# A change to a kernel

A Trainium2 kernel in raw Bass. Each change is traced through the code before it is run; then its result is given, and at the end why.

## The inputs

From the reference program:

~~~python
D_MODEL = 1024
BATCH = 1
SEQ = 256
DEPTH = 2
DEC_BATCH = 1
DEC_SEQ = 512
PAST_LEN = 128
GRID_W = 64
N_MEM = 256
BLOCK = 128
EPS = 1e-6
ROPE_THETA = 10000.0
NEG_INF = -1e30
A_HEADS = 8
A_KV_HEADS = 2
A_HEAD_DIM = 64
A_GROUP = A_HEADS // A_KV_HEADS
A_Q = A_HEADS * A_HEAD_DIM
A_KV = A_KV_HEADS * A_HEAD_DIM
B_HEADS = 8
B_Q_RANK = 384
B_KV_RANK = 256
B_NOPE = 64
B_ROPE = 32
B_V = 64
B_QK = B_NOPE + B_ROPE
C_HEADS = 8
C_KV_HEADS = 2
C_HEAD_DIM = 64
C_GROUP = C_HEADS // C_KV_HEADS
C_WINDOW = 128
C_Q = C_HEADS * C_HEAD_DIM
C_KV = C_KV_HEADS * C_HEAD_DIM
X_HEADS = 4
X_HEAD_DIM = 64
X_Q = X_HEADS * X_HEAD_DIM
N_BRANCH = 4
N_EXPERTS = 16
EC_FACTOR = 2
D_EXPERT = 1024
A_WIDTH = A_Q + 2 * A_KV
B_WIDTH = B_Q_RANK + B_KV_RANK + B_ROPE
C_WIDTH = C_Q + 2 * C_KV
X_WIDTH = X_Q
IN_A = 0
IN_B = IN_A + A_WIDTH
IN_C = IN_B + B_WIDTH
IN_X = IN_C + C_WIDTH
IN_G = IN_X + X_WIDTH
IN_WIDTH = IN_G + N_BRANCH * D_MODEL
BR_A = 0
BR_B = BR_A + A_Q
BR_X = BR_C + C_Q
~~~

The reference program's inputs, by name, type and shape:

~~~text
x_prompt: float32 [1, 256, 1024]
x_sample: float32 [1, 512, 1024]
mem_prompt: float32 [1, 256, 1024]
mem_sample: float32 [1, 256, 1024]
norm1_g: float32 [2, 1024]
w_in: float32 [2, 1024, 6560]
a_q_norm: float32 [2, 64]
a_k_norm: float32 [2, 64]
b_q_a_norm: float32 [2, 384]
b_w_q_b: float32 [2, 384, 768]
b_kv_a_norm: float32 [2, 256]
b_w_kv_b: float32 [2, 256, 1024]
b_q_norm: float32 [2, 96]
b_k_norm: float32 [2, 96]
c_q_norm: float32 [2, 64]
c_k_norm: float32 [2, 64]
c_sink: float32 [2, 8]
x_q_norm: float32 [2, 64]
x_k_norm: float32 [2, 64]
mem_norm_g: float32 [2, 1024]
w_mem_kv: float32 [2, 1024, 512]
w_branch: float32 [2, 1792, 1024]
w_out: float32 [2, 1024, 1024]
norm2_g: float32 [2, 1024]
w_router: float32 [2, 1024, 16]
w_gate_up: float32 [2, 16, 1024, 2048]
w_down: float32 [2, 16, 1024, 1024]
~~~

## The kernel

This version passes the check below. Parts that the changes do not touch are left out, as marked.

~~~python
from contextlib import ExitStack
import concourse.bass as bass
from concourse import mybir
F32 = mybir.dt.float32
F32R = mybir.dt.float32r
U32 = mybir.dt.uint32
ALU = mybir.AluOpType
ACT = mybir.ActivationFunctionType
AX = mybir.AxisListType
P = 128
DEPTH = 2
D = 1024
KD = D // P
SEQS = [(0, 2), (2, 4)]
# ... lines 15 to 23 left out
CAP = sum(CAPS)
# ... lines 25 to 30 left out
NGATE = 16
# ... lines 32 to 40 left out
MWEIGHTS = 7
# ... lines 42 to 46 left out
class Signal:
    def __init__(self, sem, n, unit=1, lead=LEAD):
        self.sem, self.n, self.unit, self.lead = sem, n, unit, lead
    def start(self, eng):
        if self.lead:
            eng.sem_inc(self.sem, self.lead * self.unit)
    def at(self, layer, k):
        return (layer * self.n + k + 1 + self.lead) * self.unit
class Branch:
# ... lines 56 to 64 left out
    def hs(self, u):
        return sum(last for *_, last in self.units[:u])
    def last_prep(self, it):
        return self.prep0 + (it + 1) * self.nprep - 1
    def nkt(self, s):
        return 2 if self.name == "X" else SEQS[s][1]
# ... lines 71 to 77 left out
    def key_tile(self, s):
        return 2 * s if self.name == "X" else SEQS[s][0]
# ... lines 80 to 93 left out
BR = {
# ... lines 95 to 97 left out
    "X": Branch("X", 1, 4, HD, 144, 48, 12, 66, 8),
# ... lines 99 to 102 left out
def gate_plan(slots):
    cost = [n + 32 for _, _, n in GPARTS for _ in range(3 * KD)]
    steps = [(i, m) for i in range(4) for m in range(3 * KD)]
    plan, done, spent = [[] for _ in range(slots)], {}, 0
# ... lines 107 to 125 left out
PER = {"A": 12, "B": 12, "C": 8, "X": 12}
FRONT = {"A": 5, "B": 0, "C": 5, "X": 7}
FIRST = {"A": 1, "B": 1, "C": 2, "X": 1}
HI_AT = {12: (1, 3, 5, 7), 8: (0, 2, 3, 5)}
LO_AT = {12: (2, 4, 6, 8), 8: (1, 3, 4, 6)}
def gate_of(name, it):
    return {"A": 2 * it, "B": 4 + it, "C": 8 + 3 * it, "X": 14}[name]
# ... lines 133 to 137 left out
def build(nc, x_in, mem_in, w, gains, tables, y_prompt, y_sample):
    ctx = ExitStack()
    with ctx:
        def sb(name, shape, dt=F32):
            return ctx.enter_context(nc.sbuf_tensor(name, shape, dt))
        signals = []
        def sig(name, n, unit=1, lead=LEAD):
            s = Signal(ctx.enter_context(nc.semaphore(name)), n, unit, lead)
            signals.append(s)
            return s
# ... lines 148 to 339 left out
        def m_weight(w):
            raw, hi = w % 2, 2 + w % 2
            k = 2 if w == MWEIGHTS - 1 else 4
            return tuple(t.rearrange("p (k n) -> p k n", k=k) for t in (mw_raw[:, raw, :], mw_r[:, hi, :], mw_r[:, raw, :]))
        def o_parts(b):
            return ((o_raw0, o_hi0, o_lo0), (o_raw1, o_hi1, o_lo1), (o_raw0, o_hi0, o_lo0), (oX, oX_hi, oX_lo))[b]
        O_PART0 = (0, 4, 10, 8)
# ... lines 347 to 373 left out
        bank = [ctx.enter_context(nc.psum_tensor(f"bank{i}", [P, 512], F32)) for i in range(8)]
        def row_bank(i, h):
            return bank[(0 if i < MT + 2 else 4) + 2 * (i % 2) + h]
        def row_turned_to(i, hi):
            if i < MT:
                return (memT_hi if hi else memT_lo), slice(i * P, (i + 1) * P)
            return (hT_hi if hi else hT_lo), slice((i - MT) * P, (i - MT + 1) * P)
# ... lines 381 to 390 left out
        passed = {e: ctx.enter_context(nc.semaphore(f"passed_{e}")) for e in ("act", "pool", "pe", "dve", "sp")}
# ... lines 392 to 420 left out
        bc_root = sig("bc_root", 1)
        bc_done = sig("bc_done", 1)
        pq_done = sig("pq_done", NPREP)
        prep_t = sig("prep_t", 74)
        prep_ev = sig("prep_ev", 74)
        prep_lo = sig("prep_lo", 32)
        x_twice = sig("x_twice", 1)
        bw_in = [dma_sig(f"bw_in{i}", 4) for i in range(2)]
        bp_mm = sig("bp_mm", 24)
        bp_ev = sig("bp_ev", 24)
        sc_mm = sig("sc_mm", 168)
        sc_max = sig("sc_max", 168)
        c_bias = sig("c_bias", 48)
        p_exp = sig("p_exp", 168)
        p_rec = sig("p_rec", 168)
        p_norm = sig("p_norm", 168)
        p_turn = sig("p_turn", 168)
        p_ev = sig("p_ev", 168)
        p_lo = sig("p_lo", 168)
        v_hi = sig("v_hi", 9)
        v_lo = sig("v_lo", 9)
        pv_mm = sig("pv_mm", 56)
        o_half = sig("o_half", 56)
        o_ev = sig("o_ev", 56)
        o_out = dma_sig("o_out", 12)
        o_in = [dma_sig(f"o_in{i}", 1) for i in range(3)]
        fg_mm = sig("fg_mm", 4 * NGATE)
# ... lines 448 to 456 stand in the diff
        br_mm = sig("br_mm", 64)
        br_ev = sig("br_ev", 64)
        acc_made = sig("acc_made", 20)
        acc_own = sig("acc_own", 4)
        mt_hi = sig("mt_hi", KD)
        mt_lo = sig("mt_lo", KD)
        wo_in = [dma_sig(f"wo_in{i}", 1) for i in range(4)]
        wo_hi_made = sig("wo_hi_made", 4)
        wo_lo_made = sig("wo_lo_made", 4)
        x_in2 = dma_sig("x_in2", 1)
        out_mm = sig("out_mm", 12)
        out_ev = sig("out_ev", 12)
        r2_root = sig("r2_root", 6)
        xg_made = sig("xg_made", 12)
        r2_inv = sig("r2_inv", 6)
        r2_normed = sig("r2_normed", 5)
        h_last = sig("h_last", 1)
        x_out = dma_sig("x_out", 5)
        x_last = sig("x_last", 1, 16, 0)
        h_out = [dma_sig(f"h_out{i}", 3) for i in range(2)]
        r2_turn = sig("r2_turn", 12)
        r2_ev = sig("r2_ev", 12)
        rl_mm = sig("rl_mm", 6)
        rl_max = sig("rl_max", 6)
        rl_exp = sig("rl_exp", 6)
        rl_aff = sig("rl_aff", 6)
        aff_t = sig("aff_t", 2)
# ... lines 484 to 507 left out
        def z_part(j, hi):
            if j in (3, 4):
                return (z_hi if hi else z_lo)[:, j - 3, :]
            if j == 7:
                return z_hi[:, 0 if hi else 1, :]
            return (whi if hi else wlo)[:, j % 2, :]
        def z_columns(g, k, hi):
            j = next(j for j, (n, k0, k1) in Z_PIECES.items() if n == g and k0 <= k < k1)
            i, width = k - Z_PIECES[j][1], Z_COLS[g][1]
            return z_part(j, hi)[:, i * width:(i + 1) * width]
# ... lines 518 to 538 left out
        def v_raw(br, it):
            if br.name == "B":
                return VS[:].rearrange("p t (h c) -> p t h c", h=2)
            if br.name == "X":
                return mkv[:, :, 4 * HD:8 * HD].rearrange("p t (h c) -> p t h c", h=4)
            return Z[:, 2, :, (2 + it) * HD:(3 + it) * HD]
        def o_of(br, h, s):
            t0, nt = SEQS[s]
            r, c = slice(h % 2 * HD, (h % 2 + 1) * HD), slice(t0 * P, (t0 + nt) * P)
            if br.name == "X":
# ... lines 549 to 552 left out
        def v_parts(br):
            return {"B": VLB, "X": VLX}[br.name] if br.name in "BX" else VL2
        def v_index(br, it):
            return {"A": 0, "B": 2, "C": 6, "X": 8}[br.name] + it
# ... lines 557 to 575 left out
        def _(sp):
# ... lines 577 to 607 left out
            for l in range(DEPTH):
# ... lines 609 to 690 left out
                sp.sem_inc(passed["sp"], 1)
                sp.wait_ge(prep_t.sem, prep_t.at(l, BR["X"].last_prep(0)))
                def load_o(b):
                    sp.dma_start(o_parts(b)[0][:], o_rows[4 * b * P:4 * (b + 1) * P, :].rearrange("(k p) n -> p k n", p=P))\
                      .then_inc(o_in[b].sem, 16)
                def load_branch(w):
                    src = kpn(lay(w_branch, l))
                    src = src[:, 4 * (w // 2):4 * (w // 2) + 4, w % 2 * 512:(w % 2 + 1) * 512] if w < 6 else src[:, 12:14, :]
                    sp.dma_start(m_weight(w)[0], src).then_inc(mw_in[w % 2].sem, 16)
# ... lines 700 to 716 left out
                for i in range(2):
                    sp.wait_ge(fg_out[i].sem, fg_out[i].at(l, 2 * NGATE - 1))
                    sp.sem_inc(passed["sp"], 1)
# ... lines 720 to 724 left out
                for p in range(6):
                    sp.wait_ge(br_mm.sem, br_mm.at(l, 8 * p + 7))
                    if p + 2 < MWEIGHTS:
# ... lines 728 to 757 left out
                for i, t in enumerate(TILES):
                    if i == NT - 1:
                        sp.wait_ge(out_mm.sem, out_mm.at(l, 11))
                        for n in range(3):
                            load_half_m(n, 0, m_in_half[n])
                        load_pair_m(l * NE, 3)
                        continue
                    sp.wait_ge(r2_normed.sem, r2_normed.at(l, i))
                    sp.dma_start(x_rows(l, t), X2[:, t, :]).then_inc(x_out.sem, 16)
                    sp.dma_start(h_rows[t * P:(t + 1) * P, :], H2[:, i % 2, :]).then_inc(h_out[i % 2].sem, 16)
                sp.wait_ge(xs_in.sem, xs_in.at(l, 0))
                for n in range(3):
                    load_half_m(n, 1, m_in_pair[n])
                for i in range(4):
                    load_down(l * NE, i)
                with sp.Fori(0, NE - 1) as e:
                    m_loads(e)
            sp.wait_ge(x_out.sem, x_out.at(DEPTH - 1, 4))
            sp.wait_ge(x_last.sem, x_last.at(DEPTH - 1, 0))
            sp.wait_ge(y_done.sem, y_done.at(DEPTH - 1, NE - 1))
        @block.gpsimd
        def _(pool):
            start_signals(pool, 0)
            pool.memset(ones[:], 1.0)
            pool.memset(eps_t[:], EPS)
            pool.drain()
            pool.affine_select(out=ident[:], in_=ones[:], compare_op=ALU.is_equal, fill=0.0, base=0,
                               pattern=[[-1, P]], channel_multiplier=1).then_inc(s_cst, 1)
# ... lines 786 to 791 stand in the diff
                    pool.wait_ge(p_rec.sem, p_rec.at(l, br.unit0 + it * nu + u))
                    pool.sem_inc(passed["pool"], 1)
# ... lines 794 to 799 stand in the diff
                        norm_p(l, BR[name], it)
                        if name == "C" and it == 0:
                            for t in range(MT):
                                ins = pool.tensor_copy(KX[:, t, :, :].rearrange("p h (c d) -> p h c d", c=2),
                                                       mkv[:, t, 0:4 * HD].rearrange("p (h d) -> p h d", h=4)
                                                       .unsqueeze(2).to_broadcast([P, 4, 2, HD]))
                            ins.then_inc(x_twice.sem, 1)
                norm_p(l, BR["X"], 0)
                for i in [*range(16), 16, 18, 20, 22]:
                    c = i % 8
                    pool.wait_ge(br_ev.sem, br_ev.at(l, 17 + 2 * i))
                    pool.tensor_tensor(mT[:, c, :], mT[:, c, :], gp[:, i % 2, :], ALU.add).then_inc(acc_made.sem, 1)
                def gather(e, col):
                    pool.tensor_copy(ig[:], idxT[:, bass.ds(col, 1)]).then_inc(ig_ok.sem, 1)
                    pool.wait_ge(ig_ok.sem, ig_ok.at(l, e - 1))
                    pool.sem_inc(passed["pool"], 1)
                    pool.indirect_dma_start(XS[:], None, h_rows[:, :], bass.IndirectOffsetOnAxis(ap=ig[:], axis=0))\
                        .then_inc(xs_in.sem, 16)
                pool.wait_ge(gn2_in.sem, gn2_in.at(l, 0))
                pool.sem_inc(passed["pool"], 1)
                for g in POOL_ROWS:
                    i, cols = g // 2, slice(g % 2 * 512, g % 2 * 512 + 512)
                    pool.wait_ge(h_out[i % 2].sem, h_out[i % 2].at(l, i // 2 - 1))
                    pool.sem_inc(passed["pool"], 1)
                    pool.wait_ge(out_ev.sem, out_ev.at(l, g))
                    pool.tensor_tensor(H2[:, i % 2, cols], X2[:, TILES[i], cols], g_n2[:, cols], ALU.mult).then_inc(xg_made.sem, 1)
                pool.wait_ge(out_ev.sem, out_ev.at(l, 2 * NT - 1))
                pool.dma_start(x_rows(l, TILES[NT - 1]), X2[:, TILES[NT - 1], :]).then_inc(x_last.sem, 16)
                pool.wait_ge(r2_turn.sem, r2_turn.at(l, 2 * NT - 1))
                pool.sem_inc(passed["pool"], 1)
                pool.wait_ge(r2_inv.sem, r2_inv.at(l, NT - 1))
                pool.sem_inc(passed["pool"], 1)
                i = (NT - 1) % 2
                pool.tensor_scalar(H2[:, i, :], H2[:, i, :], row_rt[:, i:i + 1], 1.0, ALU.mult, ALU.mult).then_inc(h_last.sem, 1)
                for i in range(2):
                    pool.wait_ge(h_out[i].sem, h_out[i].at(l, 2))
                    pool.sem_inc(passed["pool"], 1)
                pool.wait_ge(top_ev.sem, top_ev.at(l, 0))
                pool.sem_inc(passed["pool"], 1)
# ... lines 839 to 841 left out
                def expert(e, first, last):
                    if not last:
                        col = 1 if first else pool.snap(e + 1)
                        pool.wait_ge(xs_t.sem, xs_t.at(l, 2 * e + 1))
                        pool.sem_inc(passed["pool"], 1)
                        gather(e + 1, col)
                    if not first:
# ... lines 849 to 851 left out
                        pool.sem_inc(y_done.sem, 1)
# ... lines 853 to 855 left out
                    pool.sem_inc(passed["pool"], 1)
                    if l + 1 == DEPTH:
# ... lines 858 to 861 left out
                        pool.sem_inc(passed["pool"], 1)
                    if first:
                        pool.wait_ge(x_out.sem, x_out.at(l, 4))
                        pool.sem_inc(passed["pool"], 1)
                        pool.wait_ge(x_last.sem, x_last.at(l, 0))
                        pool.sem_inc(passed["pool"], 1)
                    pool.wait_ge(y_ev.sem, y_ev.at(l, 2 * e + 1))
                    pool.sem_inc(passed["pool"], 1)
# ... lines 870 to 878 left out
                    if last:
# ... lines 880 to 882 left out
                        pool.sem_inc(y_done.sem, 1)
# ... lines 884 to 888 left out
        def _(act):
            def hi_gemm(l, slot, k, used, last_use):
                act.wait_ge(w_in_slot[slot].sem, w_in_slot[slot].at(l, k))
                act.wait_ge(used.sem, used.at(l, last_use))
                act.activation(whi[:, slot, :], wraw[:, slot, :], ACT.Copy).then_inc(hi_made.sem, 1)
            def hi_quarter(l, i, slot, k, used, last_use, part):
                if i == 0:
                    act.wait_ge(w_in_slot[slot].sem, w_in_slot[slot].at(l, k))
                    act.sem_inc(passed["act"], 1)
                    act.wait_ge(used.sem, used.at(l, last_use))
                c = slice(i * 512, (i + 1) * 512)
                act.activation(whi[:, slot, c], wraw[:, slot, c], ACT.Copy).then_inc(hi_part.sem, 1)
            def gate_copy(l, g, i):
                n = GPARTS[i][2]
                act.wait_ge(fg_mm.sem, fg_mm.at(l, 4 * g + i))
                act.wait_ge(fg_out[i % 2].sem, fg_out[i % 2].at(l, 2 * g + i // 2 - 1))
                act.activation(fgs[:, i % 2, 0:n], gate_banks[i % 2][:, 0:n], ACT.Copy).then_inc(fg_ev.sem, 1)
            def hi_moe(l, e, pos):
# ... lines 907 to 909 left out
                act.activation(m_hi(pos), m_raw(pos), ACT.Copy).then_inc(hi_made.sem, 1)
            def row_squares(l, n):
                act.wait_ge(xin_in[n].sem, xin_in[n].at(l, 0))
                act.sem_inc(passed["act"], 1)
# ... lines 914 to 920 left out
            def mem_copy(l, g):
                c = g // MT
                act.wait_ge(mem_mm.sem, mem_mm.at(l, g))
                act.activation(mkv[:, g % MT, c * CW:(c + 1) * CW], bank[4 + (g + 2) % 4][:, 0:CW], ACT.Copy)\
                   .then_inc(mem_ev.sem, 1)
            def row_high(l, i):
                act.wait_ge(row_turned.sem, row_turned.at(l, i))
                to, c = row_turned_to(i, True)
                for h in range(2):
                    ins = act.activation(to[:, 4 * h:4 * h + 4, c],
                                         row_bank(i, h)[:].rearrange("p (k n) -> p k n", k=4), ACT.Copy)
                ins.then_inc(row_hi.sem, 1)
            def z_copy(l, g, t):
# ... lines 934 to 936 left out
                if g == 0:
                    ins = act.activation(Z[:, 0, t, :], b[:, 0:256], ACT.Copy)
                elif g == 1:
                    ins = act.activation(Z[:, 1:3, t, :], b[:].rearrange("p (c n) -> p c n", c=2), ACT.Copy)
                elif g == 2:
                    ins = act.activation(ZB[:, t, 0:416], b[:, 0:416], ACT.Copy)
                else:
                    act.activation(ZB[:, t, 416:640], b[:, 0:224], ACT.Copy)
                    ins = act.activation(krope[:, t, :], b[:, 224:256], ACT.Copy)
                ins.then_inc(z_ev.sem, 1)
            def z_high(l, j):
# ... lines 948 to 952 left out
                act.activation(z_part(j, True)[:, 0:n], wraw[:, j % 2, 0:n], ACT.Copy).then_inc(hi_made.sem, 1)
# ... lines 954 to 962 left out
            def prep_copies(l, k0, parts):
                for i, (dst, rows, cols) in enumerate(parts):
                    act.wait_ge(prep_t.sem, prep_t.at(l, k0 + i))
                    act.activation(dst, prep_banks[i % 3][0:rows, 0:cols], ACT.Copy)\
# ... lines 967 to 974 left out
                act.activation(stat[:, 0:NT], stat[:, 0:NT], ACT.Sqrt, bias=eps_t[:, 0:1], scale=1.0 / QR)
                act.activation(stat[:, NT:2 * NT], stat[:, NT:2 * NT], ACT.Sqrt, bias=eps_t[:, 0:1], scale=1.0 / KVR)\
                   .then_inc(bc_root.sem, 1)
            def cx_square(l, it, u):
                if u not in CX_AT or (it, CX_AT[u]) not in CX_PIECES:
                    return
                h = CX_AT[u]
                n = CX_PIECES.index((it, h))
                act.drain()
                act.wait_ge(cx_sum.sem, cx_sum.at(l, n - 1))
                src = cx_piece(it, h)
                act.activation(sq_c[:].rearrange("p (t n) -> p t n", t=src.shape[1]), src, ACT.Square).then_inc(cx_sq.sem, 1)
            def cx_roots(l, c):
                act.wait_ge(cx_sum.sem, cx_sum.at(l, max(n for n, (p, h) in enumerate(CX_PIECES) if p == c)))
                return act.activation(cx_stat(c), cx_stat(c), ACT.Sqrt, bias=eps_t[:, 0:1], scale=1.0 / HD)
            def out_half(l, br, it, u):
                h, s, t, last = br.units[u]
                act.wait_ge(pv_mm.sem, pv_mm.at(l, br.hs0 + it * (2 * br.heads) + br.hs(u)))
                if br.name != "X":
                    n = it * (br.heads // 2) + br.pair0 + h // 2
                    act.wait_ge(o_out.sem, o_out.at(l, n - (1 if br.name == "B" else 2)))
                act.activation(o_of(br, h, s), o_bank(h, s, slice(HD, P)), ACT.Copy).then_inc(o_half.sem, 1)
            def v_high(l, br, it):
                act.activation(v_parts(br)[:][..., 0:HD], v_raw(br, it), ACT.Copy).then_inc(v_hi.sem, 1)
            def o_high(l, b, k):
                if b < 3:
                    act.wait_ge(o_in[b].sem, o_in[b].at(l, 0))
# ... lines 1002 to 1018 stand in the diff
                per, g0 = PER[br.name], gate_of(br.name, it)
                copies = {}
                for c in range(nu // per):
                    _, done = gate_slots(br.name, c, nu // per)
                    for i in range(4):
                        copies.setdefault(c * per + done[i] + (done[i] >= 0), []).append((g0 + c, i))
                def exps(u):
                    h, s, t, last = br.units[u]
                    n = br.window(u)[1] * P
                    act.wait_ge(sc_max.sem, sc_max.at(l, u0 + u))
                    if br.name == "C":
                        n += 1
                        src = PR[:, u % 3, 0:n]
                    else:
                        act.wait_ge(p_turn.sem, p_turn.at(l, u0 + u - 3))
                        src = score_banks[u % 3][:, 0:n]
                    act.activation(PR[:, u % 3, 0:n], src, ACT.Exp, bias=nmax[:, u % 4:u % 4 + 1],
                                   accum_out=psums[:, u % 4:u % 4 + 1]).then_inc(p_exp.sem, 1)
                exps(0)
                exps(1)
                v_high(l, br, it)
                for g, i in copies.get(-1, []):
                    gate_copy(l, g, i)
                for u, (h, s, t, last) in enumerate(br.units):
                    if u >= 2 and br.units[u - 2][3]:
                        out_half(l, br, it, u - 2)
                    if u + 2 < nu:
                        exps(u + 2)
                    act.wait_ge(p_turn.sem, p_turn.at(l, u0 + u))
                    t0, _ = SEQS[s]
                    if t == t0:
                        act.wait_ge(pv_mm.sem, pv_mm.at(l, br.hs0 + it * (2 * br.heads) + br.hs(u) - 1))
                    k0, n = br.window(u)
                    act.activation(PH[:, k0:k0 + n, (t - t0) * P:(t - t0 + 1) * P],
                                   bank[3 + u % 2][:, 0:n * P].rearrange("p (k n) -> p k n", k=n), ACT.Copy)\
# ... lines 1054 to 1061 stand in the diff
                        hi_quarter(l, HI_AT[per].index(u % per), *halves[u // per])
                for u in (nu, nu + 1):
                    for g, i in copies.get(u, []):
                        gate_copy(l, g, i)
                if br.name == "B" and it == br.its - 1:
                    cx_roots(l, 3).then_inc(x_root.sem, 1)
                    act.preload_act_table(ACT.Exp)
                for u in (nu - 2, nu - 1):
                    if br.units[u][3]:
                        out_half(l, br, it, u)
            def squares_a(l):
                act.activation(sq_q, zq, ACT.Square)
                act.activation(sq_m, mkv[:, :, 0:256], ACT.Square)
                act.activation(sq_k, zk, ACT.Square).then_inc(pq_sq.sem, 1)
            def turned_ac(l, br, it):
                k0 = it * br.nprep + br.prep0
                prep_copies(l, k0, [(K2[:, 0, c:c + n], P, n) for c, n in ((0, 512), (512, 256))])
                for i in range(2, 6):
                    j, (c, n) = i // 2 - 1, ((0, 512), (512, 256))[i % 2]
                    b = prep_banks[i % 3]
                    act.wait_ge(prep_t.sem, prep_t.at(l, k0 + i))
                    act.activation(Q4[0:HD, 2 * j, c:c + n], b[0:HD, 0:n], ACT.Copy)
                    act.activation(Q4[HD:P, 2 * j + 1, c:c + n], b[HD:P, 0:n], ACT.Copy).then_inc(prep_ev.sem, 1)
            for t, name, done in ((g_mem, "mem_norm_g", row_gain_in[0]), (g_n1, "norm1_g", row_gain_in[1])):
                act.dma_start(t[:], gains[name][0:1, :].to_broadcast([P, D])).then_inc(done.sem, 16)
            start_signals(act, 2)
            act.preload_act_table(ACT.Sqrt)
            act.wait_ge(s_cst, 1)
            for l in range(DEPTH):
                if l == 0:
# ... lines 1092 to 1097 left out
                    def first_high(h, loaded, value, done):
                        act.wait_ge(loaded, value)
                        c = slice(h * SLOT // 2, (h + 1) * SLOT // 2)
                        act.activation(whi[:, 0, c], wraw[:, 0, c], ACT.Copy).then_inc(done, 1)
# ... lines 1102 to 1148 left out
                for it in range(BR["A"].its):
# ... lines 1150 to 1152 left out
                    attend(l, BR["A"], it, [[(1, 4, z_mm, 3 * NT - 1, 0), (0, 5, fg_mm, 3, 1)],
                                            [(1, 5, fg_mm, 7, 2), (0, 6, fg_mm, 11, 3)]][it])
                prep_copies(l, B_CPREP0, [(cT[:, k, c:c + n], P, n) for k in range(5) for c, n in ((0, 512), (512, 256))])
                br = BR["B"]
                for i2 in range(br.its // 2):
                    for sub in range(2):
                        it = i2 * 2 + sub
                        hi_gemm(l, 1, it + 6, fg_mm, it * 4 + 15)
                        for t in range(NT):
# ... lines 1162 to 1164 left out
                            act.activation(QS[:, t * 2 * BQK:(t + 1) * 2 * BQK], b[:, 0:2 * BQK], ACT.Copy)
                            act.activation(KS[:, t * 2 * BQK:(t + 1) * 2 * BQK].rearrange("p (h c) -> p h c", h=2)[:, :, 0:HD],
                                           kv[:, :, 0:HD], ACT.Copy)
                            act.activation(VS[:, t, :].rearrange("p (h c) -> p h c", h=2), kv[:, :, HD:2 * HD], ACT.Copy)\
# ... lines 1169 to 1173 left out
                        for t in range(NT):
                            act.wait_ge(z_mm.sem, z_mm.at(l, it * NT + (ZX * NT + t)))
                            act.sem_inc(passed["act"], 1)
                            act.activation(Z[:, it, t, :], bank[3 + t % 3][:, 0:256], ACT.Copy)\
# ... lines 1178 to 1187 left out
                for it in range(BR["C"].its):
                    turned_ac(l, BR["C"], it)
                    attend(l, BR["C"], it, [((m + 20) % 2, (m + 20) // 2, fg_mm, 4 * (6 + m) + 3, 7 + m)
                                            for m in range(3 * it + 1, 3 * it + 4)])
                br = BR["X"]
                act.wait_ge(o_out.sem, o_out.at(l, 10))
                act.sem_inc(passed["act"], 1)
                for i, (kind, n, *half) in enumerate(X_PARTS):
                    b = prep_banks[i % 3]
                    act.wait_ge(prep_t.sem, prep_t.at(l, br.prep0 + i + int(X_PARTS[i] == ("Q", 1, 0))))
                    if kind == "K":
                        act.activation(xk(n, 0), b[:], ACT.Copy).then_inc(prep_ev.sem, 1)
                        continue
                    c, w = ((0, 512), (512, 256))[half[0]]
                    act.activation(xq[2 * n][0:HD, c:c + w], b[0:HD, 0:w], ACT.Copy)
                    act.activation(xq[2 * n + 1][HD:P, c:c + w], b[HD:P, 0:w], ACT.Copy).then_inc(prep_ev.sem, 1)
                attend(l, br, 0, [(1, 13, fg_mm, 4 * 13 + 3, 14)])
                def weight_high(w, used):
                    act.wait_ge(mw_in[w % 2].sem, mw_in[w % 2].at(l, w // 2))
                    act.sem_inc(passed["act"], 1)
                    act.wait_ge(used.sem, used.at(l, 4 * 15 + 3 if w == 1 else 8 * (w - 2) + 7))
                    raw, hi, _ = m_weight(w)
                    act.activation(hi, raw, ACT.Copy).then_inc(mw_hi.sem, 1)
                def out_high(q):
                    act.wait_ge(wo_in[q].sem, wo_in[q].at(l, 0))
                    act.sem_inc(passed["act"], 1)
                    act.wait_ge(br_mm.sem, br_mm.at(l, 31 if q < 2 else 47))
                    if q < 2:
                        ins = act.activation((wo_hi0, wo_hi1)[q][:], wo_raw(q), ACT.Copy)
                    else:
                        for h in range(2):
                            ins = act.activation(((wo_hi2a, wo_hi2b), (wo_hi3a, wo_hi3b))[q - 2][h][:],
                                                 wo_raw(q)[:, 2 * h:2 * h + 2, :], ACT.Copy)
                    ins.then_inc(wo_hi_made.sem, 1)
                def merged_high(c):
# ... lines 1223 to 1226 left out
                    act.sem_inc(passed["act"], 1)
                    act.activation(mT_hi[:, c, :], mT[:, c, :], ACT.Copy).then_inc(mt_hi.sem, 1)
                for p in range(MSTEPS):
# ... lines 1230 to 1232 left out
                    if p + 1 < MWEIGHTS:
                        weight_high(p + 1, br_mm if p else fg_mm)
                    if p in (0, 2):
                        for k in range(4):
                            o_high(l, (1, None, 2)[p], k)
                    if p == 1:
                        for k in range(2):
                            o_high(l, 3, k)
# ... lines 1241 to 1258 left out
                def turned_high(t, h):
                    act.wait_ge(rl_mm.sem, rl_mm.at(l, t - 1))
                    act.wait_ge(r2_turn.sem, r2_turn.at(l, 2 * t + h))
                    act.activation(H2T[:, 4 * h:4 * h + 4, :], bank[4 + h][:].rearrange("p (k n) -> p k n", k=4),
                                   ACT.Copy).then_inc(r2_ev.sem, 1)
                mean_square(0)
                for t in range(NT):
# ... lines 1266 to 1274 left out
                    if t < NT - 1:
                        act.wait_ge(r2_inv.sem, r2_inv.at(l, t))
                        act.activation(H2[:, t % 2, :], H2[:, t % 2, :], ACT.Copy, scale=row_rt[:, t % 2:t % 2 + 1])\
# ... lines 1278 to 1282 left out
                    if t == NSAMPLE - 1:
                        act.wait_ge(aff_t.sem, aff_t.at(l, 0))
                        act.activation(affT[:, SEQS[1][0] * P:NTOK], bank[7][0:NE, :], ACT.Copy).then_inc(aff_ev.sem, 1)
# ... lines 1286 to 1289 left out
                for pos in range(AHEAD):
                    act.wait_ge(m_in_half[pos].sem, m_in_half[pos].at(l, 0))
                    act.wait_ge(m_used.sem, m_used.at(l, pos - WSLOTS))
                    act.activation(m_hi(pos), m_raw(pos), ACT.Copy).then_inc(hi_made.sem, 1)
                def part_copies(l, turned, k, b, dst, done):
                    act.wait_ge(turned.sem, turned.at(l, k))
                    act.activation(dst, bank[b][:, 0:4 * CAP].rearrange("p (k n) -> p k n", k=4), ACT.Copy)\
                       .then_inc(done.sem, 1)
                act.wait_ge(x_out.sem, x_out.at(l, 4))
                act.sem_inc(passed["act"], 1)
                act.wait_ge(x_last.sem, x_last.at(l, 0))
                act.sem_inc(passed["act"], 1)
# ... lines 1302 to 1314 left out
                def expert(e, last):
                    for pos in range(MPOS):
# ... lines 1317 to 1331 left out
                        if pos in (10, 11):
# ... lines 1333 to 1335 left out
                            act.sem_inc(passed["act"], 1)
                            act.wait_ge(m_used.sem, m_used.at(l, MPOS * e + pos))
                            act.sem_inc(passed["act"], 1)
                            gate = valT[:, bass.ds(ex, 1)] if not last else valT[:, ex:ex + 1]
                            act.activation(YS[:, i * 512:(i + 1) * 512], bank[4 + i][0:CAP, :], ACT.Copy, scale=gate)\
# ... lines 1341 to 1348 left out
        def _(dve):
# ... lines 1350 to 1372 left out
            def row_low(l, i):
                dve.wait_ge(row_hi.sem, row_hi.at(l, i))
                (lo, c), (hi, _) = row_turned_to(i, False), row_turned_to(i, True)
                for h in range(2):
                    ins = dve.tensor_tensor(lo[:, 4 * h:4 * h + 4, c],
                                            row_bank(i, h)[:].rearrange("p (k n) -> p k n", k=4),
                                            hi[:, 4 * h:4 * h + 4, c], ALU.subtract)
# ... lines 1380 to 1392 left out
            def inv_roots(l, k, parts):
                dve.wait_ge(pq_sq.sem, pq_sq.at(l, k))
                for c, n, size, src in parts:
                    ins = dve.tensor_reduce(stat[:, c:c + n], src, AX.X, ALU.add)
# ... lines 1397 to 1432 left out
            def norms_a(l, between):
                dve.wait_ge(pq_sq.sem, pq_sq.at(l, PREP_A))
                dve.tensor_reduce(stat[:, 0:48], sq_q.rearrange("p r (g d) -> p (r g) d", d=HD), AX.X, ALU.add)
                dve.tensor_reduce(stat_m[:], sq_m.rearrange("p t (g d) -> p (t g) d", d=HD), AX.X, ALU.add)
                dve.tensor_reduce(stat[:, 48:60], sq_k.rearrange("p t (g d) -> p (t g) d", d=HD), AX.X, ALU.add)\
# ... lines 1438 to 1456 left out
            def cx_norm(l, it, u):
                if u - 1 in CX_AT and (it, CX_AT[u - 1]) in CX_PIECES:
# ... lines 1459 to 1462 left out
                    dve.tensor_reduce(stat_c[:, c:c + 12], sq_c[:].rearrange("p (g d) -> p g d", d=HD), AX.X, ALU.add)\
# ... lines 1464 to 1492 left out
            def double_keys(name):
                for h in range(2):
                    dve.tensor_copy(k_twice[name][h].rearrange("p t (c d) -> p t c d", c=2),
                                    Z[:, 2, :, h * HD:(h + 1) * HD].unsqueeze(2).to_broadcast([P, NT, 2, HD]))
            def bc_norm(l, t):
                if t == 0:
                    dve.wait_ge(bc_root.sem, bc_root.at(l, 0))
                    dve.reciprocal(stat[:, 0:2 * NT], stat[:, 0:2 * NT])
                    dve.drain()
                dve.scalar_tensor_tensor(out=ZB[:, t, 0:QR], in0=ZB[:, t, 0:QR], scalar=stat[:, t:t + 1],
                                         in1=g_bc[:, 0:QR], op0=ALU.mult, op1=ALU.mult)
                dve.scalar_tensor_tensor(out=ZB[:, t, QR:QR + KVR], in0=ZB[:, t, QR:QR + KVR],
                                         scalar=stat[:, NT + t:NT + t + 1], in1=g_bc[:, QR:QR + KVR],
                                         op0=ALU.mult, op1=ALU.mult)
                if t == NT - 1:
                    dve.drain().then_inc(bc_done.sem, 1)
            def low_ac(l, br, it, i):
                k0 = it * br.nprep + br.prep0
                c, n = ((0, 512), (512, 256))[i % 2]
                b = prep_banks[i % 3]
                dve.wait_ge(prep_ev.sem, prep_ev.at(l, k0 + i))
                if i < 2:
                    dve.tensor_tensor(K2[:, 1, c:c + n], b[:, 0:n], K2[:, 0, c:c + n], ALU.subtract)\
                       .then_inc(prep_lo.sem, 1)
                    return
                j = i // 2 - 1
                dve.tensor_tensor(Q4[HD:P, 2 * j, c:c + n], b[0:HD, 0:n], Q4[0:HD, 2 * j, c:c + n], ALU.subtract)
# ... lines 1520 to 1535 stand in the diff
                u0 = br.unit0 + it * nu
                per = PER[br.name]
                if br.name == "C":
                    c = it * 4
                    dve.tensor_copy(it_slope[:], slopes[:, bass.ds(c, 4)])
                    dve.tensor_copy(it_sink[:], sinks[:, bass.ds(c, 4)])
                    dve.drain()
                def biased(u):
                    h, s, t, last = br.units[u]
                    k0, n = br.window(u)
                    n *= P
                    dve.wait_ge(sc_mm.sem, sc_mm.at(l, u0 + u))
                    dve.wait_ge(p_turn.sem, p_turn.at(l, u0 + u - 3))
                    o = (3 - (t - SEQS[s][0]) + k0) * P
                    dve.tensor_copy(PR[:, u % 3, n:n + 1], it_sink[:, h:h + 1])
                    dve.scalar_tensor_tensor(out=PR[:, u % 3, 0:n], in0=ndist[:, o:o + n], scalar=it_slope[:, h:h + 1],
                                             in1=score_banks[u % 3][:, 0:n], op0=ALU.mult, op1=ALU.add).then_inc(c_bias.sem, 1)
                def top(u):
                    n = br.window(u)[1] * P + 1
                    dve.wait_ge(c_bias.sem, c_bias.at(l, it * nu + u))
                    dve.tensor_reduce(nmax[:, u % 4:u % 4 + 1], PR[:, u % 3, 0:n], AX.X, ALU.max, negate=True)\
                       .then_inc(sc_max.sem, 1)
                def maxima(u):
                    n = br.window(u)[1] * P
                    dve.wait_ge(sc_mm.sem, sc_mm.at(l, u0 + u))
                    dve.tensor_reduce(nmax[:, u % 4:u % 4 + 1], score_banks[u % 3][:, 0:n], AX.X, ALU.max, negate=True)\
                       .then_inc(sc_max.sem, 1)
# ... lines 1563 to 1588 left out
                for u, (h, s, t, last) in enumerate(br.units):
# ... lines 1590 to 1612 left out
                    if br.name == "X":
# ... lines 1614 to 1625 left out
            for l in range(DEPTH):
# ... lines 1627 to 1689 left out
                        dve.drain().then_inc(krope_in.sem, 1)
                        n = 2 * NT * BQK
                        inv_roots(l, it + PREP_BP,
                                  [(0, 24, BQK, SQ[:, 0:2 * n].rearrange("p (g d) -> p g d", d=BQK))])
                        for i, T in enumerate((QS, KS)):
                            by_stat(T[:, 0:n].unsqueeze(1), 12 * i, 1, 12, BQK)
                        dve.drain()
                        for i, T in enumerate((QS, KS)):
                            by_gain(T[:, 0:n].unsqueeze(1), g_b[:, i, :], 1, 12, BQK)
                        dve.drain()
                        rope_b(QS, 0)
                        rope_b(KS, 768)
                        dve.drain().then_inc(pq_done.sem, 1)
                        attend(l, br, it, [(0, it + 4)])
                for it in range(BR["C"].its):
                    if it == 0:
                        dve.tensor_scalar(PH[:, 0, 256:512], ndist[:, 0:256], 0.0, None, ALU.mult)
                        dve.tensor_scalar(PL[:, 0, 256:512], ndist[:, 0:256], 0.0, None, ALU.mult)
                    attend(l, BR["C"], it, [((m + 20) % 2, 7 + m) for m in range(3 * it + 1, 3 * it + 4)])
                for i, (kind, n, *half) in enumerate(X_PARTS):
                    b = prep_banks[i % 3]
                    dve.wait_ge(prep_ev.sem, prep_ev.at(l, BR["X"].prep0 + i))
                    if kind == "K":
                        dve.tensor_tensor(xk(n, 1), b[:], xk(n, 0), ALU.subtract).then_inc(prep_lo.sem, 1)
                        continue
                    c, w = ((0, 512), (512, 256))[half[0]]
                    even, odd = xq[2 * n], xq[2 * n + 1]
# ... lines 1717 to 1724 stand in the diff
                    dve.wait_ge(wo_hi_made.sem, wo_hi_made.at(l, q))
                    for h in range(2):
                        k = slice(2 * h, 2 * h + 2)
                        hi = ((wo_hi0[:, k], wo_hi1[:, k])[q] if q < 2 else
                              ((wo_hi2a, wo_hi2b), (wo_hi3a, wo_hi3b))[q - 2][h][:])
                        ins = dve.tensor_tensor(wo_lo(q)[:, k, :], wo_raw(q)[:, k, :], hi, ALU.subtract)
                    ins.then_inc(wo_lo_made.sem, 1)
                def merged_low(c):
                    dve.wait_ge(mt_hi.sem, mt_hi.at(l, c))
                    dve.tensor_tensor(mT_lo[:, c, :], mT[:, c, :], mT_hi[:, c, :], ALU.subtract).then_inc(mt_lo.sem, 1)
                for p in range(MSTEPS):
                    for i in range(4):
                        dve.wait_ge(g_sig.sem, g_sig.at(l, 4 * p + i))
                        n0, c = 4 * (p - 2) + i, 4 * (p % 2) + i
                        own = p >= 6 and c % 2 == 1
                        for h, (t0, n) in enumerate(((256, 512), (0, 256))):
                            q = 8 * p + 2 * i + h
                            dve.wait_ge(br_mm.sem, br_mm.at(l, q))
                            if own and c >= 3:
                                dve.wait_ge(acc_own.sem, acc_own.at(l, c // 2 - 1))
                            elif p >= 2:
                                dve.wait_ge(acc_made.sem, acc_made.at(l, 15 + c // 2 if p >= 6 and c >= 2 else n0 - 2))
                            out = mT[:, c, t0:t0 + n] if p < 2 else gp[:, n0 % 2, t0:t0 + n]
                            dve.tensor_tensor(out, G[:, p % 2, i, t0:t0 + n], bank[q % 8][:, 0:n], ALU.mult).then_inc(br_ev.sem, 1)
                        if own:
                            dve.wait_ge(br_ev.sem, br_ev.at(l, 8 * p + 2 * i + 1))
                            dve.tensor_tensor(mT[:, c, :], mT[:, c, :], gp[:, 1, :], ALU.add).then_inc(acc_own.sem, 1)
                        if i == 0 and p + 1 < MWEIGHTS:
                            weight_low(p + 1)
                        if p == 0:
                            o_low(l, 1, i)
                        if p == 1 and i >= 2:
                            o_low(l, 3, i - 2)
                        if p == 2 and i >= 2:
                            o_low(l, 2, 2 * i - 4)
                            o_low(l, 2, 2 * i - 3)
# ... lines 1761 to 1783 left out
                def affinity(i):
                    dve.wait_ge(rl_mm.sem, rl_mm.at(l, i))
                    dve.tensor_reduce(rst[:, i, 0:1], bank[6][:, 0:NE], AX.X, ALU.max, negate=True)
# ... lines 1787 to 1853 left out
                def low_parts(hi_done, k, b, dst, hi, done):
                    dve.wait_ge(hi_done.sem, hi_done.at(l, k))
                    dve.tensor_tensor(dst, bank[b][:, 0:4 * CAP].rearrange("p (k n) -> p k n", k=4), hi, ALU.subtract)\
# ... lines 1857 to 1891 left out
        def _(pe):
# ... lines 1893 to 1903 left out
            def group3(out, t, slot, width, hi=hT_hi, lo=hT_lo, ks=range(KD)):
# ... lines 1905 to 1907 left out
                for k in ks:
                    ins = product3(out, hi[:, k, c], lo[:, k, c], wh[:, k, :], wl[:, k, :], k == 0, k == KD - 1)
# ... lines 1910 to 1929 left out
            def gate_part(l, g, i, m, j):
# ... lines 1931 to 1940 left out
                if m == 3 * KD - 1:
                    ins.then_inc(fg_mm.sem, 1)
            def attend(l, br, it, j0):
# ... lines 1944 to 1949 left out
                def scores(u):
# ... lines 1951 to 1958 left out
                    if br.name == "X":
# ... lines 1960 to 2026 left out
            for l in range(DEPTH):
# ... lines 2028 to 2068 left out
                pe.sem_inc(passed["pe"], 1)
# ... lines 2070 to 2097 left out
                br = BR["X"]
                pe.wait_ge(x_twice.sem, x_twice.at(l, 0))
                pe.sem_inc(passed["pe"], 1)
                for i, (kind, n, *half) in enumerate(X_PARTS):
# ... lines 2102 to 2112 left out
                    if i:
                        for part, m in gate_slots("X", 0, 2)[0][i - 1 - FRONT["X"]]:
                            gate_part(l, gate_of("X", 0), part, m, 26)
                attend(l, br, 0, 26)
                for p in range(MSTEPS):
                    b, w = p // 2, min(p, MWEIGHTS - 1)
                    nk = 2 if b == 3 else 4
                    pe.wait_ge(mw_lo.sem, mw_lo.at(l, 3 + w))
                    pe.wait_ge(oc_lo.sem, oc_lo.at(l, O_PART0[b] + nk - 1))
                    _, wh, wl = m_weight(w)
                    _, oh, ol = o_parts(b)
                    for i in range(4):
                        c = slice((i if b < 3 else 4 * (p % 2) + i) * P, (i + 1 if b < 3 else 4 * (p % 2) + i + 1) * P)
                        for h, (t0, n) in enumerate(((256, 512), (0, 256))):
                            q = 8 * p + 2 * i + h
                            pe.wait_ge(br_ev.sem, br_ev.at(l, q - 8))
                            if q == 5:
                                pe.wait_ge(o_ev.sem, o_ev.at(l, 55))
                                pe.sem_inc(passed["pe"], 1)
                            if q == 6:
                                pe.wait_ge(fg_ev.sem, fg_ev.at(l, 4 * NGATE - 1))
                                pe.sem_inc(passed["pe"], 1)
# ... lines 2135 to 2169 left out
                def turn_affinities(s):
                    i0, n = (NSAMPLE, NT - NSAMPLE) if s == 0 else (0, NSAMPLE)
                    pe.wait_ge(rl_aff.sem, rl_aff.at(l, i0 + n - 1))
                    pe.sem_inc(passed["pe"], 1)
# ... lines 2174 to 2211 left out
                pe.sem_inc(passed["pe"], 1)
# ... lines 2213 to 2228 left out
                def expert(e, last):
                    pe.wait_ge(xs_lo.sem, xs_lo.at(l, 2 * e + 1))
                    for pos in range(MPOS):
                        pe.wait_ge(lo_made.sem, lo_made.at(l, m_lo_index(e, pos)))
                        wh, wl = m_hi(pos), m_lo(pos)
                        if pos < 8:
                            if pos % 4 == 0:
                                pe.wait_ge(act_ok.sem, act_ok.at(l, 2 * e + (pos // 4 - 2)))
                            out, hi, lo, half = bank[pos // 2][0:CAP, :], xsT_hi, xsT_lo, pos % 2
                        else:
# ... lines 2239 to 2243 left out
                            out, hi, lo = bank[4 + i][0:CAP, :], aT_hi, aT_lo
                        for k in range(4):
                            kk = half * 4 + k
                            ins = product3(out, hi[:, kk, :], lo[:, kk, :], wh[:, k, :], wl[:, k, :],
# ... lines 2248 to 2265 left out
def shape_tables():
# ... lines 2267 to 2274 left out
    pos = np.concatenate([np.arange(n * P) for _, n in SEQS])
# ... lines 2276 to 2286 left out
def kernel(**inputs):
# ... lines 2288 to 2304 left out
    outs = [nc.dram_tensor(f"out_{i}_dram", (1, n * P, D), _mybir.dt.float32, kind="ExternalOutput").ap()
            for i, (_, n) in enumerate(SEQS)]
# ... lines 2307 to 2309 left out
~~~

## The check

Each version is built for the chip and then run in the instruction-level simulator with its race detector on. The run must end, and the outputs must be finite and agree with the reference within bounds. A version can fail by a data race, a semaphore race, a deadlock, NaN or inf, wrong values, a read of memory that it has not written, or a refusal by the build. The simulator fills memory that was never written with NaN and refuses most reads of bytes that still belong to an earlier tile.

## Change 1, to the kernel above

~~~diff
--- before.py
+++ after.py
@@ -448,9 +448,11 @@
         fg_ev = sig("fg_ev", 4 * NGATE)
         fg_out = [dma_sig(f"fg_out{i}", 2 * NGATE) for i in range(2)]
         mw_in = [dma_sig(f"mw_in{i}", 4 - i) for i in range(2)]
-        mw_hi = sig("mw_hi", 3 + MWEIGHTS)
+        mw_hi = sig("mw_hi", MWEIGHTS - 1)
+        mw0_hi = sig("mw0_hi", 4)
+        o0_hi = sig("o0_hi", 4)
         mw_lo = sig("mw_lo", 3 + MWEIGHTS)
-        oc_hi = sig("oc_hi", 14)
+        oc_hi = sig("oc_hi", 10)
         oc_lo = sig("oc_lo", 14)
         g_in = [dma_sig(f"g_in{i}", 4) for i in range(2)]
         g_sig = sig("g_sig", 32)
@@ -786,6 +788,23 @@
             pool.wait_ge(xin_in[4].sem, (LEAD + 1) * 16)
             for t, src in ((cosB, "cosB"), (sinB, "sinB"), (ndist, "ndist"), (slopes, "slopes")):
                 pool.dma_start(t[:], tables[src]).then_inc(s_tab, 16)
+            def merge_high(l, u):
+                if u in (13, 15, 17, 19):
+                    i = (u - 13) // 2
+                    if i == 0:
+                        pool.wait_ge(mw_in[0].sem, mw_in[0].at(l, 0))
+                        pool.sem_inc(passed["pool"], 1)
+                        pool.wait_ge(fg_mm.sem, fg_mm.at(l, 4 * 14 + 3))
+                        pool.sem_inc(passed["pool"], 1)
+                    raw, hi, _ = m_weight(0)
+                    pool.tensor_copy(hi[:, i, :], raw[:, i, :]).then_inc(mw0_hi.sem, 1)
+                if u in (14, 16, 18, 23):
+                    i = min(3, (u - 14) // 2)
+                    if i == 0:
+                        pool.wait_ge(o_in[0].sem, o_in[0].at(l, 0))
+                        pool.sem_inc(passed["pool"], 1)
+                    raw, hi, _ = o_parts(0)
+                    pool.tensor_copy(hi[:, i, :], raw[:, i, :]).then_inc(o0_hi.sem, 1)
             def norm_p(l, br, it):
                 nu = len(br.units)
                 for u, (h, s, t, last) in enumerate(br.units):
@@ -794,6 +813,8 @@
                     n = br.window(u)[1] * P
                     pool.tensor_scalar(PR[:, u % 3, 0:n], PR[:, u % 3, 0:n], prec[:, u % 4:u % 4 + 1], 1.0,
                                        ALU.mult, ALU.mult).then_inc(p_norm.sem, 1)
+                    if br.name == "X":
+                        merge_high(l, u)
             for l in range(DEPTH):
                 for name in "ABC":
                     for it in range(BR[name].its):
@@ -1002,17 +1023,6 @@
                     act.sem_inc(passed["act"], 1)
                 raw, hi, _ = o_parts(b)
                 act.activation(hi[:, k, :], raw[:, k, :], ACT.Copy).then_inc(oc_hi.sem, 1)
-            def merge_high(l, u):
-                if u in (13, 15, 17, 19):
-                    i = (u - 13) // 2
-                    if i == 0:
-                        act.wait_ge(mw_in[0].sem, mw_in[0].at(l, 0))
-                        act.sem_inc(passed["act"], 1)
-                        act.wait_ge(fg_mm.sem, fg_mm.at(l, 4 * 14 + 3))
-                    raw, hi, _ = m_weight(0)
-                    act.activation(hi[:, i, :], raw[:, i, :], ACT.Copy).then_inc(mw_hi.sem, 1)
-                if u in (14, 16, 18, 21):
-                    o_high(l, 0, (u - 14) // 2)
             def attend(l, br, it, halves):
                 nu = len(br.units)
                 u0 = br.unit0 + it * nu
@@ -1054,8 +1064,6 @@
                        .then_inc(p_ev.sem, 1)
                     if br.name == "B":
                         cx_square(l, it, u)
-                    if br.name == "X":
-                        merge_high(l, u)
                     for g, i in copies.get(u, []):
                         gate_copy(l, g, i)
                     if u % per in HI_AT[per] and u // per < len(halves):
@@ -1520,16 +1528,17 @@
                 dve.tensor_tensor(Q4[0:HD, 2 * j + 1, c:c + n], b[HD:P, 0:n], Q4[HD:P, 2 * j + 1, c:c + n], ALU.subtract)\
                    .then_inc(prep_lo.sem, 1)
             def o_low(l, b, k):
-                dve.wait_ge(oc_hi.sem, oc_hi.at(l, O_PART0[b] + k))
+                hi_of, n = (o0_hi, k) if b == 0 else (oc_hi, O_PART0[b] + k - 4)
+                dve.wait_ge(hi_of.sem, hi_of.at(l, n))
                 raw, hi, lo = o_parts(b)
                 dve.tensor_tensor(lo[:, k, :], raw[:, k, :], hi[:, k, :], ALU.subtract).then_inc(oc_lo.sem, 1)
             def merge_low(l, u):
                 if u in (14, 16, 18, 20):
                     i = (u - 14) // 2
-                    dve.wait_ge(mw_hi.sem, mw_hi.at(l, i))
+                    dve.wait_ge(mw0_hi.sem, mw0_hi.at(l, i))
                     raw, hi, lo = m_weight(0)
                     dve.tensor_tensor(lo[:, i, :], raw[:, i, :], hi[:, i, :], ALU.subtract).then_inc(mw_lo.sem, 1)
-                if u in (15, 17, 19, 22):
+                if u in (15, 17, 19):
                     o_low(l, 0, (u - 15) // 2)
             def attend(l, br, it, quarters):
                 nu = len(br.units)
@@ -1717,8 +1726,9 @@
                     dve.tensor_tensor(even[HD:P, c:c + w], b[0:HD, 0:w], even[0:HD, c:c + w], ALU.subtract)
                     dve.tensor_tensor(odd[0:HD, c:c + w], b[HD:P, 0:w], odd[HD:P, c:c + w], ALU.subtract).then_inc(prep_lo.sem, 1)
                 attend(l, BR["X"], 0, [(1, 14)])
+                o_low(l, 0, 3)
                 def weight_low(w):
-                    dve.wait_ge(mw_hi.sem, mw_hi.at(l, 3 + w))
+                    dve.wait_ge(mw_hi.sem, mw_hi.at(l, w - 1))
                     raw, hi, lo = m_weight(w)
                     dve.tensor_tensor(lo, raw, hi, ALU.subtract).then_inc(mw_lo.sem, 1)
                 def out_low(q):
~~~

### Trace

1. Hunks in order.
 - Signals: `mw_hi` goes from 10 to `MWEIGHTS - 1` = 6 per layer. `mw0_hi` (4) and `o0_hi` (4) are new. `oc_hi` goes from 14 to 10.
 - GpSimd gains `merge_high`, copying weight 0 (`mw_raw[:, 0]` to `mw_r[:, 2]`) and `o_raw0` to `o_hi0`.
 - `norm_p` calls it for X.
 - ScalarE loses `merge_high` and its call.
 - VectorE: `o_low`, `merge_low` and `weight_low` wait on new names or indices. Part 3 of `o_low(l, 0, ...)` moves from u = 22 to after `attend`.

2. Counts for `mw_hi`. The remaining increments come from `weight_high(p + 1)` with `p + 1 < MWEIGHTS`, so w = 1..6, six per layer. `weight_low(w)` waits `mw_hi.at(l, w - 1)`: w = 1 gives index 0, w = 3 gives 2, w = 6 gives 5. With n = 6 the layer 1 values start at 6 + 1 + lead, after the six of layer 0. The constant and the indices agree.

3. Counts for `oc_hi`. ScalarE order is b = 1 (four) at p = 0, b = 3 (two) at p = 1, b = 2 (four) at p = 2, so ten. `O_PART0 = (0, 4, 10, 8)` minus 4 gives b = 1: 0..3, b = 3: 4..5, b = 2: 6..9. These match the increment order. b = 0 uses `o0_hi` index k, 0..3.

4. Counts for the new signals. `merge_high` runs for u in 13, 15, 17, 19: i = 0..3, four `mw0_hi`. For u in 14, 16, 18, 23: `min(3, (u-14)//2)` gives 0, 1, 2, and for 23 `9//2 = 4` clipped to 3. Four `o0_hi`, all parts covered once. X has `norm_p` called once per layer. `p_rec` is 168 units in all. The X unit list is left out, but per 12 with `gate_slots("X", 0, 2)` means two chunks, so 24 units and u = 23 is the last.

5. `oc_lo` and `mw_lo` are unchanged totals. VectorE emits b = 0 parts at u = 15, 17, 19 and then after `attend`, still before any b = 1 part, since the p loop comes later. TensorE at p = 0 waits `oc_lo.at(l, 3)`, the fourth increment, which is now that late part. `mw_lo.at(l, 3)` is met by u = 20. No reader sees a part before it is made.

6. Can GpSimd block the softmax chain for ever at u = 13? It first issues norm 13, then waits `mw_in[0]` and `fg_mm.at(l, 59)`. While blocked, P tiles 0..13 are normalised and 14 is not. Gate 14 is chunk 0 of X, slots up to 11 (plus the front slots). ScalarE's copies of it sit at `c * per + done[i] + (done[i] >= 0)`, at most key 12, and iteration 12 needs no `p_turn` past 12. Its `exps(14)` waits `p_turn` 11. So TensorE can finish gate 14 without norm 14, and the count 59 arrives.

7. Does the DMA behind `mw_in[0]` or `o_in[0]` wait for something GpSimd withholds? The SP lines between `load_branch` and the `fg_out` waits are left out. What is printed: SP has passed the last X prep, and the old ScalarE waited for the same DMA in iteration 13, after `exps(15)` was issued. A load gated on norm 14 would be needed for a cycle; no printed line shows one. This stays unseen, not closed.

8. VectorE against GpSimd. At u = 14 VectorE waits `mw0_hi` 0, issued by GpSimd after norm 13. GpSimd needs `p_rec` 13, and ScalarE's PH copy of unit 13 already depends on it. At u = 15 the need is the u = 14 copy; at 17, 16; at 19, 18; at 20, the weight part of 19. Each request looks backward by one unit. The late `o_low(l, 0, 3)` needs the copy after norm 23, whose `p_rec` 23 is issued within `attend`. Keeping part 3 inside u = 22 would have asked for a copy placed at 23; the diff moves it out. No cycle here.

9. Bytes written by a new engine: is `mw_r[:, 2]` free? `fg_mm` 59 is kept as a wait on GpSimd, so TensorE's reads for gate 14 are finished. `o_hi0`: earlier only ScalarE wrote it at iteration 14. Might that region alias something ScalarE used earlier in its own order? GpSimd at u = 14 follows `p_rec` 14, which follows `p_exp` 14, and `exps(14)` is in ScalarE's iteration 12, behind all earlier branches and X prep copies. VectorE's earlier work is behind `p_rec` too. TensorE's old branch reads lie before `sc_mm` of X. The allocations themselves are left out.

10. VectorE's `lo` writes used to inherit order from ScalarE. Now `mw0_hi` carries the `fg_mm` 59 wait, and VectorE also follows ScalarE's `p_ev` in its own loop. The order survives.

11. Reuse afterwards. Raw slot 0 is reloaded by `load_branch(2)` after `br_mm.at(l, 7)`; TensorE waited `mw_lo` index 3, VectorE waited `mw0_hi`, GpSimd had read. `weight_high(2)` rewrites `mw_r[:, 2]` after `br_mm` 8*0+7. `o_raw0` and `o_hi0` are next used for b = 2 at p = 4 and p = 5. ScalarE's `o_high(l, 2, k)` waits `o_in[2]`, whose SP load position is left out; the TensorE reads of b = 0 end with p = 1, and they follow `oc_lo` 3 and so GpSimd's last copy. That chain includes the new writer.

12. Waits removed from ScalarE: `mw_in[0]` index 0, `fg_mm` 59, `o_in[0]`. The first is followed by its own wait for index 1 at w = 2, and that load is issued only after `br_mm` 7. `fg_mm` 59 is still met in `gate_copy(l, 14, 3)`. `o_in[0]` is not used elsewhere on ScalarE, as b = 1 uses `o_in[1]`.

13. Legality. GpSimd copies SBUF to SBUF, no PSUM; the Trainium skill's PSUM page bars only PSUM operands. Shapes are [128, 512] both sides for the `m_weight(0)` copies, with k = 4. Input data come from DMA, so no Q7 core reads another core's fresh output. Does a GpSimd copy round to the hi format as ScalarE's Copy does? The dtype lines are left out and the Trainium skill does not say. The lo part is raw minus the stored hi, so any rounding stays compensated; an unrounded hi would at worst lose the low product.

14. Semaphores: two more. The printed list is under the 256 on the core, of which some are reserved, though some are left out. The `start_signals` calls of the five engines together cover all `signals`; waits on the new names all use nonnegative indices, so lead placement does not expose them.

15. Weighing: counts, part indices and the backward-looking waits agree. The riskiest access is GpSimd's write of `mw_r[:, 2]` during X, closed by `pool.wait_ge(fg_mm.sem, fg_mm.at(l, 4 * 14 + 3))`. The residual risks are an unseen alias of `o_hi0` (race) and an unseen SP gate (hang). The forecast is a pass.

Verdict before the run: it passes the check (chance of passing: 82 in 100).

### Result

The version passed the check. It also gave the right result on a Trainium2 chip.

## Why change 1 passed

A near version failed with a semaphore race:

~~~text
SemaphoreRace: Activation (I-4338) increments semaphore 192:oc_hi from 20 to 21 and is not ordered after DVE (I-8969)'s wait for it >= 20, which can be met by Pool (I-1534) (incremented it to 20) and also by this update: on hardware the wait may pass after either.
~~~

From that version to this one:

~~~diff
--- before.py
+++ after.py
@@ -449,7 +449,9 @@
         fg_out = [dma_sig(f"fg_out{i}", 2 * NGATE) for i in range(2)]
         mw_in = [dma_sig(f"mw_in{i}", 4 - i) for i in range(2)]
-        mw_hi = sig("mw_hi", 3 + MWEIGHTS)
+        mw_hi = sig("mw_hi", MWEIGHTS - 1)
+        mw0_hi = sig("mw0_hi", 4)
+        o0_hi = sig("o0_hi", 4)
         mw_lo = sig("mw_lo", 3 + MWEIGHTS)
-        oc_hi = sig("oc_hi", 14)
+        oc_hi = sig("oc_hi", 10)
         oc_lo = sig("oc_lo", 14)
         g_in = [dma_sig(f"g_in{i}", 4) for i in range(2)]
@@ -796,5 +798,5 @@
                         pool.sem_inc(passed["pool"], 1)
                     raw, hi, _ = m_weight(0)
-                    pool.tensor_copy(hi[:, i, :], raw[:, i, :]).then_inc(mw_hi.sem, 1)
+                    pool.tensor_copy(hi[:, i, :], raw[:, i, :]).then_inc(mw0_hi.sem, 1)
                 if u in (14, 16, 18, 23):
                     i = min(3, (u - 14) // 2)
@@ -803,5 +805,5 @@
                         pool.sem_inc(passed["pool"], 1)
                     raw, hi, _ = o_parts(0)
-                    pool.tensor_copy(hi[:, i, :], raw[:, i, :]).then_inc(oc_hi.sem, 1)
+                    pool.tensor_copy(hi[:, i, :], raw[:, i, :]).then_inc(o0_hi.sem, 1)
             def norm_p(l, br, it):
                 nu = len(br.units)
@@ -1527,5 +1529,6 @@
                    .then_inc(prep_lo.sem, 1)
             def o_low(l, b, k):
-                dve.wait_ge(oc_hi.sem, oc_hi.at(l, O_PART0[b] + k))
+                hi_of, n = (o0_hi, k) if b == 0 else (oc_hi, O_PART0[b] + k - 4)
+                dve.wait_ge(hi_of.sem, hi_of.at(l, n))
                 raw, hi, lo = o_parts(b)
                 dve.tensor_tensor(lo[:, k, :], raw[:, k, :], hi[:, k, :], ALU.subtract).then_inc(oc_lo.sem, 1)
@@ -1533,5 +1536,5 @@
                 if u in (14, 16, 18, 20):
                     i = (u - 14) // 2
-                    dve.wait_ge(mw_hi.sem, mw_hi.at(l, i))
+                    dve.wait_ge(mw0_hi.sem, mw0_hi.at(l, i))
                     raw, hi, lo = m_weight(0)
                     dve.tensor_tensor(lo[:, i, :], raw[:, i, :], hi[:, i, :], ALU.subtract).then_inc(mw_lo.sem, 1)
@@ -1726,5 +1729,5 @@
                 o_low(l, 0, 3)
                 def weight_low(w):
-                    dve.wait_ge(mw_hi.sem, mw_hi.at(l, 3 + w))
+                    dve.wait_ge(mw_hi.sem, mw_hi.at(l, w - 1))
                     raw, hi, lo = m_weight(w)
                     dve.tensor_tensor(lo, raw, hi, ALU.subtract).then_inc(mw_lo.sem, 1)
~~~

The easiest place to break is the sharing of a completion count when part of the copies moves to another engine. In the near version GpSimd's `o_parts(0)` copies and ScalarE's `o_high` both incremented `oc_hi`, 14 per layer.

The message shows Pool raising it to 20, Activation raising it to 21, and a DVE wait for at least 20 that either may meet. By `at`, 20 is layer 0, k = 3 with LEAD 16 (LEAD's line is left out): 0 + 3 + 1 + 16. The wait is thus likely that of `o_low(l, 0, 3)`, now after VectorE's `attend`, and the update 20 to 21 likely ScalarE's first `o_high(l, 1, k)`. No printed ScalarE wait puts that increment after VectorE's wait or after GpSimd's increment to 20, so it could stand in for the copy of part 3.

Here `then_inc(o0_hi.sem, 1)` occurs only on GpSimd, and `oc_hi` keeps ScalarE's ten. `hi_of, n = (o0_hi, k) if b == 0 else (oc_hi, O_PART0[b] + k - 4)` selects the matching count. `mw0_hi` and `mw_hi` are split likewise. Before the change one engine, ScalarE, made all these increments, and that protected the shared count.

The deciding rule, that a wait must not be met by either of two unordered increments, comes from the message.

The trace in hindsight. The forecast was right. Steps 2 to 4 decided it: six `mw_hi`, ten `oc_hi`, four each of `mw0_hi` and `o0_hi`, with matching indices. Steps 1 and 3 name incrementing engines, but no step asks whether two engines' increments could meet one wait, which is the near version's fault.

Step 11 is false in "`o_raw0` and `o_hi0` are next used for b = 2 at p = 4 and p = 5": ScalarE rewrites `o_hi0` at p = 2 through `(1, None, 2)[p]`. That is safe by a printed wait: `weight_high(3)` first waits `br_mm` 15, the end of p = 1.

The result settles the doubts about an SP gate (step 7) and an `o_hi0` alias (step 9). Steps 4, 6, 7, 9, 11, 13 and 14 rested partly on left-out lines.

To carry over. When part of a series of copies moves to another engine, list which engines increment each semaphore; if two do, check that, for every wait that the first is meant to meet, those of the second engine's increments that the wait does not count are ordered after the wait or after the increments that it counts, or that each engine has its own count with its waits renumbered.
